# A change to a kernel

A Trainium2 kernel in Tile. Each change is traced through the code before it is run; then its result is given, and at the end why.

## The inputs

From the reference program:

~~~python
D_MODEL = 1024
BATCH = 1
SEQ = 1024
DEPTH = 1
CHUNK = 64
Q_BLOCK = 128
A_HEADS = 8
A_HEAD_DIM = 64
A_WIDTH = A_HEADS * A_HEAD_DIM
IDX_HEADS = 8
IDX_DIM = 64
TOPK_MAX = 256
REL_BUCKETS = 32
REL_MAX_DIST = 128
B_WIDTH = 512
CONV_K = 31
PLE_DIM = 256
EPS = 1e-6
IN_SIZES = (A_WIDTH, A_WIDTH, A_WIDTH, A_WIDTH,
            IDX_HEADS * IDX_DIM, IDX_DIM, IDX_HEADS,
            2 * B_WIDTH, B_WIDTH,
            D_MODEL, D_MODEL)
IN_WIDTH = 4 * A_WIDTH + IDX_HEADS * IDX_DIM + IDX_DIM + IDX_HEADS + 3 * B_WIDTH + 2 * D_MODEL
kernel_name = "hybrid_dsa_conformer_gated_block"
_first_inputs = setup_inputs
_narrow_inputs = setup_inputs
~~~

The reference program's inputs, by name, type and shape:

~~~text
x: float32 [1, 1024, 1024]
p: float32 [1, 1, 1024, 256]
norm_in_g: float32 [1, 1024]
w_in: float32 [1, 1024, 6216]
conv_w: float32 [1, 31, 1, 512]
conv_b: float32 [1, 512]
conv_ln_g: float32 [1, 512]
conv_ln_b: float32 [1, 512]
w_branch_a: float32 [1, 512, 1024]
w_branch_b: float32 [1, 512, 1024]
w_out: float32 [1, 1024, 1024]
ple_norm_g: float32 [1, 1024]
w_ple_gate: float32 [1, 1024, 1024]
w_ple_proj: float32 [1, 256, 1024]
rel_bias: float32 [32, 8]
final_norm_g: float32 [1024]
~~~

## The kernel

This version passes the check below.

~~~python
from contextlib import ExitStack
import concourse.bass as bass
import concourse.tile as tile
from concourse import mybir
from concourse._compat import with_exitstack
from concourse.masks import make_identity
F32 = mybir.dt.float32
F32R = mybir.dt.float32r
BF16 = mybir.dt.bfloat16
I32 = mybir.dt.int32
AF = mybir.ActivationFunctionType
OP = mybir.AluOpType
D = 1024
T = 1024
NK = 8
NH = 8
HD = 64
TOPK = 256
EPS = 1e-6
BIG = float(2.0 ** 100)
SENT = -3.0e38
TINY = float(2.0 ** -120)
ACT_CHAINS = ((2, 3, 4), (5, 6))
DVE_CHAINS = ((7,),)
C_Q, C_K, C_V, C_ZA, C_QI, C_KI = 0, 512, 1024, 1536, 2048, 2560
C_GA, C_GB, C_ZB, C_SA, C_SB = 2632, 3144, 3656, 4168, 5192
@with_exitstack
def hybrid_block(ctx: ExitStack, tc: tile.TileContext, x, p, norm_in_g, w_in, conv_w, conv_b,
                 conv_ln_g, conv_ln_b, w_branch_a, w_branch_b, w_out, ple_norm_g, w_ple_gate,
                 w_ple_proj, rel_bias, final_norm_g, onehot, out):
    nc = tc.nc
    def hp():
        return tc.high_priority(offset=8000)
    class Pool:
        def __init__(self, name, tags, side="left"):
            self.p = tc.alloc_tile_pool(name=name, bufs=1, side=side, reuse_waits="tile")
            self.name = name
            self.tags = {t: (words, bufs) for t, words, bufs in tags}
            self.n = 0
            for t, (words, bufs) in self.tags.items():
                self.p.tile([128, words], F32, tag=t, bufs=bufs, name=f"{name}_{t}_x")
            self.p.seal()
        def __call__(self, t, dt=F32, words=None):
            w, bufs = self.tags[t]
            n = w if words is None else words
            self.n += 1
            return self.p.tile([128, n * 2 if dt == BF16 else n], dt, tag=t, bufs=bufs,
                               name=f"{self.name}_{t}{self.n}")
        def close(self):
            self.p.release()
    pp = tc.alloc_tile_pool(name="ps", bufs=1, space=bass.MemoryType.PSUM)
    psum = pp.tile([128, 4096], F32, name="psum")
    dr = ctx.enter_context(tc.tile_pool(name="dr", bufs=1, space=bass.MemoryType.DRAM))
    def bank(b, n=512):
        return psum[:, b * 512:b * 512 + n]
    def f(ap):
        return ap.bitcast(F32)
    def k3(ap, k):
        return ap.rearrange("p (k t) -> p k t", k=k)
    d_q = dr.tile([NH, 2, HD, T], F32, name="d_q")
    d_kh = dr.tile([512, T], F32, name="d_kh")
    d_kl = dr.tile([512, T], F32, name="d_kl")
    d_za = dr.tile([512, T], F32, name="d_za")
    d_zb = dr.tile([512, T], F32, name="d_zb")
    d_sb = dr.tile([D, T], F32, name="d_sb")
    d_sa = dr.tile([D, T], F32, name="d_sa")
    d_yb = dr.tile([D, T], F32, name="d_yb")
    d_tp = dr.tile([NH, 128, 384], F32, name="d_tp")
    x2d = x.rearrange("b s d -> (b s) d")
    p2d = p.rearrange("l b s d -> (l b s) d")
    out2d = out.rearrange("b s d -> (b s) d")
    CP = Pool("c", [("c", 640, 1), ("k", 8, 1), ("t", 8, 1), ("d", 8, 1)])
    cslab = CP("c")
    cw = [0]
    def const(n):
        o = cw[0]
        cw[0] += n
        return cslab[:, o:o + n]
    ident = const(128)
    make_identity(nc, ident)
    ones = const(128)
    nc.vector.memset(ones, 1.0 / 512.0)
    gcol = const(16)
    ccol = const(4 * 34).rearrange("p (c k) -> p c k", c=4)
    nhalf = const(1)
    nc.vector.memset(nhalf, -0.5)
    rstat = const(8)
    rx = const(8)
    wtok = const(48)
    cnt = const(6)
    sgm = const(6)
    sg = const(6)
    kq = const(6)
    nk = const(6)
    ts = const(6)
    need = const(6)
    kq2 = const(6)
    mx = const(32)
    sm = const(16)
    rs = const(16)
    r2 = const(8)
    r3 = const(8)
    r2b = const(8)
    keep = CP("k").bitcast(I32)[:, 0:6]
    Tt = CP("t").bitcast(I32)[:, 0:6]
    cand = CP("d").bitcast(I32)[:, 0:6]
    WP = Pool("w", [("raw", 1024, 2), ("hi", 1024, 2), ("lo", 1024, 2)])
    SP = Pool("s", [("g", 512, 4)])
    HP = Pool("h", [("h0", 4096, 1), ("h1", 4096, 1), ("l0", 4096, 1), ("l1", 4096, 1)])
    hTh = [k3(HP(f"h{i}", F32R), NK) for i in range(2)]
    hTl = [k3(HP(f"l{i}", F32R), NK) for i in range(2)]
    MP = Pool("m", [("m", 2304, 1)], side="right")
    MK = MP("m", BF16)
    def stage(dt=F32):
        return SP("g", dt)
    XP = Pool("x", [("x", 1024, 8), ("j", 512, 1)], side="right")
    xt = [XP("x") for t in range(8)]
    jk = XP("j", BF16)
    st_g = stage()[:, 0:128]
    nc.sync.dma_start(st_g[0:8], norm_in_g.rearrange("l (k p) -> (l k) p", p=128))
    nc.sync.dma_start(st_g[8:16], ple_norm_g.rearrange("l (k p) -> (l k) p", p=128))
    for t in range(8):
        nc.sync.dma_start(xt[t], x2d[t * 128:(t + 1) * 128, :])
    aux = bank(3)
    nc.tensor.transpose(aux[:, 0:16], st_g[0:16], ident[0:16, 0:16])
    nc.vector.tensor_copy(gcol, aux[:, 0:16])
    bk = 0
    for t in range(8):
        nc.scalar.activation(jk, xt[t], AF.Square, accum_out=rstat[:, t:t + 1])
        nc.gpsimd.tensor_scalar(rx[:, t:t + 1], rstat[:, t:t + 1], 1.0 / D, EPS, OP.mult, OP.add)
        nc.gpsimd.tensor_tensor(rx[:, t:t + 1], rx[:, t:t + 1], nhalf, op=OP.pow)
    for t in range(8):
        nc.vector.tensor_scalar(xt[t], xt[t], rx[:, t:t + 1], None, OP.mult)
        if t % 4 == 3:
            for k in range(NK):
                b = bk % 8
                bk += 1
                for u in range(4):
                    nc.tensor.transpose(bank(b)[:, u * 128:(u + 1) * 128],
                                        xt[t - 3 + u][:, k * 128:(k + 1) * 128], ident)
                h_ = hTh[t // 4][:, k, :]
                l_ = hTl[t // 4][:, k, :]
                with tc.high_priority(offset=16000) if t < 4 else hp():
                    nc.scalar.activation(h_, bank(b), AF.Copy, scale=gcol[:, k:k + 1])
                    nc.vector.scalar_tensor_tensor(l_, bank(b), gcol[:, k:k + 1], f(h_), OP.mult, OP.subtract)
    XP.close()
    def wsrc(ap):
        return ap.rearrange("l (k p) c -> (l p) k c", p=128)
    wpools, wn = [WP], [0]
    def load_w(src, cols, nk_=NK, g=None, pool=None):
        if pool is None:
            wn[0] += 1
            pool = wpools[wn[0] % len(wpools)]
        w = sum(c[1] for c in cols)
        per = min(nk_, 1024 // w)
        his, los = [], []
        for a in range(0, nk_, per):
            raw = k3(pool("raw")[:, 0:per * w], per)
            hi = k3(pool("hi", F32R)[:, 0:per * w], per)
            lo = k3(pool("lo", F32R)[:, 0:per * w], per)
            o = 0
            for c0, n in cols:
                nc.sync.dma_start(raw[:, :, o:o + n], src[:, a:a + per, c0:c0 + n])
                o += n
            with hp():
                if g is None:
                    nc.scalar.copy(hi, raw)
                    nc.gpsimd.tensor_tensor(lo, raw, f(hi), op=OP.subtract)
                else:
                    for k in range(per):
                        gk = g[:, a + k:a + k + 1]
                        nc.scalar.activation(hi[:, k], raw[:, k], AF.Copy, scale=gk)
                        nc.vector.scalar_tensor_tensor(lo[:, k], raw[:, k], gk, f(hi[:, k]), OP.mult, OP.subtract)
            his += [hi[:, k] for k in range(per)]
            los += [lo[:, k] for k in range(per)]
        return his, los
    def cut(w, c0, m):
        return [(w[0][k][:, c0:c0 + m], w[1][k][:, c0:c0 + m]) for k in range(len(w[0]))]
    def hcut(t0, n):
        i, o = t0 // 512, t0 % 512
        return [(hTh[i][:, k, o:o + n], hTl[i][:, k, o:o + n]) for k in range(NK)]
    def mm3(o, Ls, Rs):
        n = len(Ls)
        for k in range(n):
            (lh, ll), (rh, rl) = Ls[k], Rs[k]
            nc.tensor.matmul(o, lh, rh, start=(k == 0), stop=False)
            nc.tensor.matmul(o, lh, rl, start=False, stop=False)
            nc.tensor.matmul(o, ll, rh, start=False, stop=(k == n - 1))
    mmb = [0]
    mbanks = [[0, 1, 2]]
    def mbank(n=512, m=128):
        b = mbanks[0][mmb[0] % len(mbanks[0])]
        mmb[0] += 1
        return psum[0:m, b * 512:b * 512 + n]
    def proj(w, c0, m, n0, n):
        o = mbank(n, m)
        mm3(o, cut(w, c0, m), hcut(n0, n))
        return o
    win = wsrc(w_in)
    WX = Pool("w3", [("raw", 1024, 2), ("hi", 1024, 2), ("lo", 1024, 2)])
    wpools.append(WX)
    UP = Pool("u", [("u", 1054, 9)])
    IP = Pool("i", [("S", 4224, 1), ("j", 512, 1), ("cs", 1024, 1), ("aj", 512, 1), ("gt", 512, 1), ("eq", 512, 1)],
              side="right")
    S = IP("S")
    wT = IP("cs")
    KH = UP("u", F32R, 1024)
    KL = UP("u", F32R, 1024)
    nblk = [128 * (i + 1) for i in range(8)]
    soff = {}
    o_ = 0
    for i in range(2, 8):
        soff[i] = o_
        o_ += nblk[i]
    w = load_w(win, [(C_KI, 72)])
    for hf in range(2):
        t0 = hf * 512
        o = proj(w, 0, 72, t0, 512)
        with hp():
            nc.scalar.copy(KH[0:64, t0:t0 + 512], o[0:64])
            nc.scalar.copy(KH[64:128, t0:t0 + 512], o[0:64])
            nc.vector.tensor_tensor(KL[0:64, t0:t0 + 512], o[0:64], f(KH[0:64, t0:t0 + 512]), op=OP.subtract)
            nc.vector.tensor_tensor(KL[64:128, t0:t0 + 512], o[0:64], f(KH[0:64, t0:t0 + 512]), op=OP.subtract)
            nc.scalar.copy(wT[0:8, t0:t0 + 512], o[64:72])
    for i in range(2, 8):
        nc.tensor.transpose(aux[:, (i - 2) * 8:(i - 1) * 8], wT[0:8, i * 128:(i + 1) * 128], ident[0:8, 0:8])
    nc.vector.tensor_scalar(wtok, aux[:, 0:48], float(HD ** -0.5 * NH ** -0.5), None, OP.mult)
    for m in range(4):
        w = load_w(win, [(C_QI + 128 * m, 128)])
        qs = [UP("u", F32R, 768) for e in range(2)]
        for t0, n in ((256, 256), (512, 512)):
            o = proj(w, 0, 128, t0, n)
            c = slice(t0 - 256, t0 - 256 + n)
            with hp():
                nc.scalar.copy(qs[0][0:64, c], o[0:64])
                nc.scalar.copy(qs[1][64:128, c], o[64:128])
                nc.vector.tensor_tensor(qs[0][64:128, c], o[0:64], f(qs[0][0:64, c]), op=OP.subtract)
                nc.vector.tensor_tensor(qs[1][0:64, c], o[64:128], f(qs[1][64:128, c]), op=OP.subtract)
        for e in range(2):
            h = 2 * m + e
            for i in range(2, 8):
                n = nblk[i]
                b_ = 4 + i % 2 + 2 * (h % 2) if i < 4 else 4 + 2 * ((i + h + 1) % 2)
                d = psum[:, b_ * 512:b_ * 512 + n]
                q_ = qs[e][:, (i - 2) * 128:(i - 1) * 128]
                for c in range(0, n, 512):
                    ce = min(c + 512, n)
                    nc.tensor.matmul(d[:, c:ce], q_, KH[:, c:ce], start=True, stop=False)
                    nc.tensor.matmul(d[:, c:ce], q_, KL[:, c:ce], start=False, stop=True)
                nc.scalar.activation(d, d, AF.Relu)
                s_ = S[:, soff[i]:soff[i] + n]
                wc = wtok[:, (i - 2) * 8 + h:(i - 2) * 8 + h + 1]
                if h == 0:
                    nc.vector.tensor_scalar(s_, d, wc, None, OP.mult)
                else:
                    nc.vector.scalar_tensor_tensor(s_, d, wc, s_, OP.mult, OP.add)
    moff = [64 * i * (i + 1) for i in range(8)]
    junk = IP("j", BF16)
    for i in range(2, 8):
        nc.vector.memset(nk[0:64, i - 2:i - 1], float(nblk[i] - 64 - (TOPK - 1)))
        nc.vector.memset(nk[64:128, i - 2:i - 1], float(nblk[i] - (TOPK - 1)))
    def sblk(i):
        return S[:, soff[i]:soff[i] + nblk[i]]
    def sentinel(i):
        e = soff[i] + nblk[i]
        nc.gpsimd.memset(S[0:64, e - 64:e], SENT)
    for i in range(2, 8):
        sentinel(i)
        nc.vector.tensor_scalar(junk[:, :nblk[i]], sblk(i), 0.0, 0.0, OP.is_ge, OP.add,
                                accum_out=cnt[:, i - 2:i - 1])
    nc.vector.tensor_scalar(sgm, cnt, TOPK - 0.5, None, OP.is_ge)
    nc.vector.tensor_scalar(sg, sgm, 2.0, -1.0, OP.mult, OP.add)
    nc.vector.tensor_scalar(kq, nk, -1.0, float(TOPK), OP.mult, OP.add)
    nc.vector.tensor_tensor(kq, kq, sgm, op=OP.mult)
    nc.vector.tensor_tensor(kq, kq, nk, op=OP.add)
    for i in range(2, 8):
        nc.vector.tensor_scalar(sblk(i), sblk(i), sg[:, i - 2:i - 1], None, OP.mult)
        sentinel(i)
    nc.vector.memset(Tt, 0)
    ajunk = IP("aj", BF16)
    for i in range(2, 7):
        nc.vector.tensor_scalar(kq2[:, i - 2:i - 1], kq[:, i - 2:i - 1], 2.0, -float(nblk[i]), OP.mult, OP.add)
    for bit in range(30, -1, -1):
        for ch in ACT_CHAINS:
            c = slice(ch[0] - 2, ch[-1] - 1)
            nc.vector.tensor_scalar(cand[:, c], Tt[:, c], ((1 << bit) - 1) - (1 << 31), None, OP.bitwise_or)
            for i in ch:
                nc.scalar.activation(ajunk[:, :nblk[i]], sblk(i), AF.Sign, bias=f(cand)[:, i - 2:i - 1],
                                     accum_out=cnt[:, i - 2:i - 1])
            nc.vector.tensor_tensor(keep[:, c], cnt[:, c], kq2[:, c], op=OP.is_ge)
            nc.vector.scalar_tensor_tensor(Tt[:, c], keep[:, c], bit, Tt[:, c], OP.logical_shift_left, OP.bitwise_or)
        for ch in DVE_CHAINS:
            c = slice(ch[0] - 2, ch[-1] - 1)
            nc.vector.tensor_scalar(cand[:, c], Tt[:, c], 1 << bit, None, OP.bitwise_or)
            for i in ch:
                nc.vector.tensor_scalar(junk[:, :nblk[i]], sblk(i), f(cand)[:, i - 2:i - 1], 0.0, OP.is_ge, OP.add,
                                        accum_out=cnt[:, i - 2:i - 1])
            nc.vector.tensor_tensor(keep[:, c], cnt[:, c], kq[:, c], op=OP.is_ge)
            nc.vector.scalar_tensor_tensor(Tt[:, c], keep[:, c], bit, Tt[:, c], OP.logical_shift_left, OP.bitwise_or)
    for ch in ACT_CHAINS:
        c = slice(ch[0] - 2, ch[-1] - 1)
        for i in ch:
            nc.vector.tensor_scalar(junk[:, :nblk[i]], sblk(i), f(Tt)[:, i - 2:i - 1], 0.0, OP.is_ge, OP.add,
                                    accum_out=cnt[:, i - 2:i - 1])
        nc.vector.tensor_tensor(sgm[:, c], cnt[:, c], kq[:, c], op=OP.is_ge)
        nc.vector.tensor_scalar(kq2[:, c], f(Tt)[:, c], 1.0 - 2.0 ** -24, None, OP.mult)
        nc.vector.tensor_tensor(ts[:, c], f(Tt)[:, c], kq2[:, c], op=OP.subtract)
        nc.vector.tensor_tensor(ts[:, c], ts[:, c], sgm[:, c], op=OP.mult)
        nc.vector.tensor_tensor(f(Tt)[:, c], kq2[:, c], ts[:, c], op=OP.add)
        nc.vector.tensor_scalar(sgm[:, c], f(Tt)[:, c], TINY, None, OP.is_gt)
        nc.vector.tensor_tensor(f(Tt)[:, c], f(Tt)[:, c], sgm[:, c], op=OP.mult)
    nc.vector.tensor_tensor(ts, f(Tt), sg, op=OP.mult)
    cs = IP("cs")
    gtm = IP("gt", BF16)
    eqm = IP("eq", BF16)
    for i in range(2, 8):
        n = nblk[i]
        c1 = slice(i - 2, i - 1)
        mk = MK[:, moff[i]:moff[i] + n]
        nc.vector.tensor_scalar(sblk(i), sblk(i), sg[:, c1], None, OP.mult)
        sentinel(i)
        nc.vector.tensor_scalar(gtm[:, :n], sblk(i), ts[:, c1], 0.0, OP.is_gt, OP.add, accum_out=cnt[:, c1])
        nc.vector.tensor_scalar(eqm[:, :n], sblk(i), ts[:, c1], BIG, OP.is_equal, OP.mult)
        nc.vector.tensor_scalar(need[:, c1], cnt[:, c1], -BIG, TOPK * BIG, OP.mult, OP.add)
        nc.vector.tensor_tensor_scan(cs[:, :n], eqm[:, :n], eqm[:, :n], 0.0, OP.add, OP.max)
        nc.vector.scalar_tensor_tensor(eqm[:, :n], cs[:, :n], need[:, c1], eqm[:, :n], OP.is_le, OP.mult)
        nc.vector.scalar_tensor_tensor(mk, gtm[:, :n], BIG, eqm[:, :n], OP.mult, OP.add)
        nc.vector.tensor_scalar(mk, mk, -BIG, None, OP.add)
    for i in range(2):
        nc.gpsimd.memset(MK[:, moff[i]:moff[i] + nblk[i]], 0.0)
        nc.gpsimd.memset(MK[0:64, moff[i] + nblk[i] - 64:moff[i] + nblk[i]], -BIG)
    mbanks[0] = [0, 1, 2, 4, 5]
    U, A = [None] * 4, [None] * 4
    cv = stage()
    nc.sync.dma_start(cv[0:31], conv_w.rearrange("l k o c -> (l k o) c"))
    nc.sync.dma_start(cv[31:32], conv_b)
    nc.sync.dma_start(cv[32:33], conv_ln_g)
    nc.sync.dma_start(cv[33:34], conv_ln_b)
    for c in range(4):
        nc.tensor.transpose(aux[:, 34 * c:34 * (c + 1)], cv[0:34, 128 * c:128 * (c + 1)], ident[0:34, 0:34])
    nc.vector.tensor_copy(ccol, aux[:, 0:136].rearrange("p (c k) -> p c k", c=4))
    for c in range(4):
        wg = load_w(win, [(C_GB + 128 * c, 128)])
        wa = load_w(win, [(C_GA + 128 * c, 128)])
        U[c] = UP("u")
        nc.gpsimd.memset(U[c][:, 0:30], 0.0)
        for hf in range(2):
            og = proj(wg, 0, 128, hf * 512, 512)
            s_ = stage()
            with hp():
                nc.scalar.activation(s_, og, AF.Sigmoid)
            oa = proj(wa, 0, 128, hf * 512, 512)
            with hp():
                nc.vector.tensor_tensor(U[c][:, 30 + hf * 512:30 + hf * 512 + 512], oa, s_, op=OP.mult)
        A[c] = UP("u", words=1024)
        nc.scalar.activation(A[c], U[c][:, 0:1024], AF.Identity, bias=ccol[:, c, 31:32], scale=ccol[:, c, 0:1])
        for j in range(1, 31):
            nc.vector.scalar_tensor_tensor(A[c], U[c][:, j:j + 1024], ccol[:, c, j:j + 1], A[c], OP.mult, OP.add)
    IP.close()
    for m in range(4):
        w = load_w(win, [(C_Q + 128 * m, 128)])
        for hf in range(2):
            t0 = hf * 512
            o = proj(w, 0, 128, t0, 512)
            a_, b_ = stage(F32R), stage(F32R)
            with hp():
                nc.scalar.activation(a_, o, AF.Copy, scale=0.125)
                nc.vector.scalar_tensor_tensor(b_, o, 0.125, f(a_), OP.mult, OP.subtract)
                for e in range(2):
                    nc.sync.dma_start(d_q[2 * m + e, 0, :, t0:t0 + 512], f(a_)[64 * e:64 * e + 64])
                    nc.sync.dma_start(d_q[2 * m + e, 1, :, t0:t0 + 512], f(b_)[64 * e:64 * e + 64])
    for m in range(4):
        w = load_w(win, [(C_K + 128 * m, 128)])
        for hf in range(2):
            t0 = hf * 512
            o = proj(w, 0, 128, t0, 512)
            a_, b_ = stage(F32R), stage(F32R)
            with hp():
                nc.scalar.copy(a_, o)
                nc.vector.tensor_tensor(b_, o, f(a_), op=OP.subtract)
                nc.sync.dma_start(d_kh[128 * m:128 * (m + 1), t0:t0 + 512], f(a_))
                nc.sync.dma_start(d_kl[128 * m:128 * (m + 1), t0:t0 + 512], f(b_))
    def gate(c0, dst, n, kind):
        for m in range(n):
            w = load_w(win, [(c0 + 128 * m, 128)])
            for hf in range(2):
                o = proj(w, 0, 128, hf * 512, 512)
                s_ = stage()
                with hp():
                    if kind == "raw":
                        nc.scalar.copy(s_, o)
                    else:
                        nc.scalar.activation(s_, o, AF.Sigmoid)
                    if kind == "silu":
                        nc.vector.tensor_tensor(s_, o, s_, op=OP.mult)
                    nc.sync.dma_start(dst[128 * m:128 * (m + 1), hf * 512:hf * 512 + 512], s_)
    gate(C_ZA, d_za, 4, "silu")
    gate(C_ZB, d_zb, 4, "silu")
    gate(C_SB, d_sb, 8, "sigmoid")
    YP = Pool("y", [("y", 1024, 8)], side="right")
    ZP = Pool("z", [("z", 512, 2)])
    z = [UP("u", words=1024) for s in range(2)]
    nc.gpsimd.tensor_tensor(z[0], A[0], A[1], op=OP.add)
    nc.gpsimd.tensor_tensor(z[0], z[0], A[2], op=OP.add)
    Yh = [YP("y", F32R) for c in range(4)]
    Yl = [YP("y", F32R) for c in range(4)]
    for hf in range(2):
        sl = slice(hf * 512, hf * 512 + 512)
        st = bank(6 + hf)
        z0, z1, z2 = z[0][:, sl], z[1][:, 0:512], z[1][:, 512:1024]
        nc.vector.tensor_tensor(z0, z0, A[3][:, sl], op=OP.add)
        nc.tensor.matmul(st, ones, z0, start=True, stop=True)
        for c in range(4):
            a_ = A[c][:, sl]
            nc.vector.tensor_tensor(a_, a_, st, op=OP.subtract)
            if c == 0:
                nc.scalar.activation(z0, a_, AF.Square)
            else:
                zc = z1 if c % 2 else z2
                nc.scalar.activation(zc, a_, AF.Square)
                nc.vector.tensor_tensor(z0, z0, zc, op=OP.add)
        nc.tensor.matmul(st, ones, z0, start=True, stop=True)
        nc.vector.tensor_scalar(z0, st, EPS, None, OP.add)
        nc.scalar.activation(z0, z0, AF.Sqrt)
        nc.vector.reciprocal(z0, z0)
        for c in range(4):
            a_ = A[c][:, sl]
            zc = z1 if c % 2 else z2
            s_ = ZP("z")
            nc.sync.dma_start(s_, d_zb[128 * c:128 * (c + 1), sl])
            nc.vector.tensor_tensor(a_, a_, z0, op=OP.mult)
            nc.scalar.activation(zc, a_, AF.Sigmoid, bias=ccol[:, c, 33:34], scale=ccol[:, c, 32:33])
            nc.scalar.activation(a_, a_, AF.Identity, bias=ccol[:, c, 33:34], scale=ccol[:, c, 32:33])
            nc.gpsimd.tensor_tensor(zc, zc, s_, op=OP.mult)
            nc.vector.tensor_tensor(a_, a_, zc, op=OP.mult)
            nc.scalar.copy(Yh[c][:, sl], a_)
            nc.vector.tensor_tensor(Yl[c][:, sl], a_, f(Yh[c][:, sl]), op=OP.subtract)
    gate(C_SA, d_sa, 8, "sigmoid")
    ZP.close()
    UP.close()
    rb, rbb, oh = stage(), stage(), stage()
    nc.sync.dma_start(rb[0:32, 0:8], rel_bias)
    nc.sync.dma_start(oh[0:32, 0:384], onehot)
    for h in range(NH):
        nc.vector.tensor_copy(rbb[0:32, 0:128], rb[0:32, h:h + 1].to_broadcast([32, 128]))
        nc.tensor.matmul(aux[:, 0:384], rbb[0:32, 0:128], oh[0:32, 0:384], start=True, stop=True)
        s_ = stage()[:, 0:384]
        nc.vector.tensor_copy(s_, aux[:, 0:384])
        nc.sync.dma_start(d_tp[h], s_)
    VP = Pool("v", [("v", 8192, 1)], side="right")
    VC = VP("v", F32R).rearrange("p (t h e) -> p t h e", t=8, h=8)
    for c in range(2):
        w = load_w(win, [(C_V + 256 * c, 256)])
        for t in range(8):
            o = mbank(256)
            mm3(o, hcut(t * 128, 128), cut(w, 0, 256))
            o4 = o.rearrange("p (h e) -> p h e", h=4)
            vh = VC[:, t, 4 * c:4 * c + 4, 0:64]
            vl = VC[:, t, 4 * c:4 * c + 4, 64:128]
            with hp():
                nc.scalar.copy(vh, o4)
                nc.vector.tensor_tensor(vl, o4, f(vh), op=OP.subtract)
    wpools.pop()
    WX.close()
    HP.close()
    EP = Pool("e", [("st", 1024, 5), ("P", 1024, 6), ("pth", 512, 2), ("ptl", 512, 2), ("d0", 512, 1), ("d1", 512, 1),
                    ("tp", 256, 2), ("mt", 256, 3), ("rb", 128, 1), ("ao", 1024, 1), ("za", 512, 1)], side="right")
    QP = Pool("q", [(f"{a}{m}", 1024, 1) for m in range(4) for a in "hl"])
    AH = [QP(f"h{m}", F32R) for m in range(4)]
    AL = [QP(f"l{m}", F32R) for m in range(4)]
    PD = [EP(f"d{j}", F32R) for j in range(2)]
    for j in range(2):
        nc.gpsimd.memset(f(PD[j])[:, 0:128], 0.0)
    pieces = {640: ((0, 256), (256, 640)), 768: ((0, 256), (256, 768)), 896: ((0, 384), (384, 896)),
              1024: ((0, 512), (512, 1024))}
    LB, PTB, OB, RB = [4, 5, 6], [0, 1], 2, 7
    cb = ct = cl = 0
    for h in range(NH):
        qs, kh, kl = EP("st", F32R), EP("st", F32R), EP("st", F32R)
        nc.sync.dma_start(f(qs), d_q[h].rearrange("s d t -> (s d) t"))
        for src, dst in ((d_kh, kh), (d_kl, kl)):
            for e in range(2):
                nc.sync.dma_start(f(dst)[64 * e:64 * e + 64], src[64 * h:64 * h + 64, :])
        tp = EP("tp")
        nc.sync.dma_start(tp, bass.AP(tensor=d_tp.tensor, offset=d_tp.offset + h * 128 * 384 + 127,
                                      ap=[[383, 128], [1, 256]]))
        if h % 2 == 0:
            ao = EP("ao")
        for j in range(4):
            pb = []
            for i in (2 * j, 2 * j + 1):
                n = nblk[i]
                P = EP("P")[:, :n]
                wl = min(n, 256)
                mt = EP("mt")[:, :wl]
                nc.gpsimd.tensor_tensor(mt, MK[:, moff[i] + n - wl:moff[i] + n], tp[:, 256 - wl:256], op=OP.add)
                q_ = qs[:, i * 128:(i + 1) * 128]
                init = 3.0e38
                cm = 4 * (cb % 8)
                c3 = slice(cb % 16, cb % 16 + 1)
                cb += 1
                for a, b in pieces.get(n, ((0, n),)):
                    L = bank(LB[cl % 3], b - a)
                    cl += 1
                    nc.tensor.matmul(L, q_, kh[:, a:b], start=True, stop=False)
                    nc.tensor.matmul(L, q_, kl[:, a:b], start=False, stop=True)
                    for u, v_ in ((a, min(b, n - wl)), (max(a, n - wl), b)):
                        if v_ <= u:
                            continue
                        mk = mt[:, u - (n - wl):v_ - (n - wl)] if u >= n - wl else MK[:, moff[i] + u:moff[i] + v_]
                        acc = mx[:, cm:cm + 1]
                        cm += 1
                        nc.vector.tensor_tensor_reduce(P[:, u:v_], L[:, u - a:v_ - a], mk, scale=-1.0, scalar=init,
                                                       op0=OP.add, op1=OP.min, accum_out=acc)
                        init = acc
                nc.scalar.activation(P, P, AF.Exp, bias=init, scale=-1.0, accum_out=sm[:, c3])
                pb.append(P)
            jc = slice(256 * (j % 2), 256 * (j % 2) + 256)
            O = bank(OB)[:, jc]
            R = bank(RB)[0:64, jc]
            c2 = slice(cb % 16 - 2 if cb % 16 else 14, cb % 16 or 16)
            rb = EP("rb").rearrange("p (b e) -> p b e", b=2)
            nc.vector.reciprocal(rs[:, c2], sm[:, c2])
            nc.vector.tensor_copy(rb, rs[:, c2].unsqueeze(2).to_broadcast([128, 2, 64]))
            for e in range(2):
                nc.tensor.transpose(R[:, 128 * e:128 * e + 128], rb[:, e, :], ident)
            for g in range(j + 1):
                pt = bank(PTB[ct % 2])
                ct += 1
                if g < j:
                    dst = (EP("pth", F32R), EP("ptl", F32R))
                    for u in range(2):
                        for e in range(2):
                            nc.tensor.transpose(pt[:, 256 * u + 128 * e:256 * u + 128 * e + 128],
                                                pb[e][:, (2 * g + u) * 128:(2 * g + u + 1) * 128], ident)
                    sl = slice(0, 512)
                    kts = ((2 * g, 0), (2 * g + 1, 256))
                else:
                    dst = PD
                    nc.tensor.transpose(pt[:, 128:256], pb[1][:, (2 * g + 1) * 128:(2 * g + 2) * 128], ident)
                    nc.tensor.transpose(pt[:, 256:384], pb[0][:, 2 * g * 128:(2 * g + 1) * 128], ident)
                    nc.tensor.transpose(pt[:, 384:512], pb[1][:, 2 * g * 128:(2 * g + 1) * 128], ident)
                    sl = slice(128, 512)
                    kts = ((2 * g, 256), (2 * g + 1, 0))
                nc.scalar.copy(dst[0][:, sl], pt[:, sl])
                nc.vector.tensor_tensor(dst[1][:, sl], pt[:, sl], f(dst[0][:, sl]), op=OP.subtract)
                for kt, c in kts:
                    for s in range(2):
                        nc.tensor.matmul(O, VC[:, kt, h, :], dst[s][:, c:c + 256],
                                         start=(g == 0 and kt == 2 * g and s == 0),
                                         stop=(g == j and kt == 2 * g + 1 and s == 1))
            ar = ao[64 * (h % 2):64 * (h % 2) + 64, 256 * j:256 * j + 256]
            nc.scalar.copy(ar, O[64:128])
            nc.vector.tensor_tensor(ar, O[0:64], ar, op=OP.add)
            nc.vector.tensor_tensor(ar, R, ar, op=OP.mult)
            if j % 2 == 1:
                cols = slice(512 * (j // 2), 512 * (j // 2) + 512)
                if h % 2 == 1:
                    r_ = slice(64 * (h - 1), 64 * (h + 1))
                    za = EP("za")
                    nc.sync.dma_start(za, d_za[r_, cols])
                    a_, b_ = AH[h // 2][:, cols], AL[h // 2][:, cols]
                    nc.gpsimd.tensor_tensor(ao[:, cols], ao[:, cols], za, op=OP.mult)
                    nc.scalar.copy(a_, ao[:, cols])
                    nc.gpsimd.tensor_tensor(b_, ao[:, cols], f(a_), op=OP.subtract)
    mbanks[0] = [3]
    wbb = wsrc(w_branch_b)
    for m in range(8):
        wb = load_w(wbb, [(128 * m, 128)], 4)
        for hf in range(2):
            sl = slice(hf * 512, hf * 512 + 512)
            s_ = stage()
            nc.sync.dma_start(s_, d_sb[128 * m:128 * (m + 1), sl])
            o = mbank()
            mm3(o, cut(wb, 0, 128), [(Yh[k][:, sl], Yl[k][:, sl]) for k in range(4)])
            with hp():
                nc.vector.tensor_tensor(s_, o, s_, op=OP.mult)
                nc.sync.dma_start(d_yb[128 * m:128 * (m + 1), sl], s_)
    EP.close()
    VP.close()
    YP.close()
    MP.close()
    FP = Pool("f", [("sa", 1024, 4), ("yb", 1024, 4)])
    GP = Pool("g", [(a, 4096, 1) for a in ("h0", "h1", "l0", "l1")], side="right")
    Mh = [k3(GP(f"h{i}", F32R), NK) for i in range(2)]
    Ml = [k3(GP(f"l{i}", F32R), NK) for i in range(2)]
    W2 = Pool("w2", [("raw", 1024, 2), ("hi", 1024, 4), ("lo", 1024, 4)], side="right")
    wba = wsrc(w_branch_a)
    fb = 0
    for m in range(8):
        if m % 2 == 0:
            wa = load_w(wba, [(128 * m, 256)], 4)
        sa, yb = FP("sa"), FP("yb")
        nc.sync.dma_start(sa, d_sa[128 * m:128 * (m + 1), :])
        nc.sync.dma_start(yb, d_yb[128 * m:128 * (m + 1), :])
        for hf in range(2):
            sl = slice(hf * 512, hf * 512 + 512)
            o = bank(fb % 8)
            fb += 1
            mm3(o, cut(wa, 128 * (m % 2), 128), [(AH[k][:, sl], AL[k][:, sl]) for k in range(4)])
            with hp():
                nc.vector.tensor_tensor(sa[:, sl], o, sa[:, sl], op=OP.mult)
                nc.vector.tensor_tensor(sa[:, sl], sa[:, sl], yb[:, sl], op=OP.add)
                nc.scalar.copy(Mh[hf][:, m, :], sa[:, sl])
                nc.vector.tensor_tensor(Ml[hf][:, m, :], sa[:, sl], f(Mh[hf][:, m, :]), op=OP.subtract)
    FP.close()
    QP.close()
    def mcut(t):
        tt = slice((t % 4) * 128, (t % 4) * 128 + 128)
        return [(Mh[t // 4][:, k, tt], Ml[t // 4][:, k, tt]) for k in range(NK)]
    OPL = Pool("o", [("x2", 8192, 1), ("j", 512, 1), ("ph", 2048, 1), ("pl", 2048, 1), ("fg", 1024, 1)])
    X2 = OPL("x2").rearrange("p (t c) -> p t c", t=8)
    for t in range(8):
        nc.sync.dma_start(X2[:, t], x2d[t * 128:(t + 1) * 128, :])
    jk2 = OPL("j", BF16)
    wo = wsrc(w_out)
    eb = 0
    for c in range(4):
        w = load_w(wo, [(256 * c, 256)], pool=W2)
        for t in range(8):
            o = bank(eb % 6, 256)
            eb += 1
            mm3(o, mcut(t), cut(w, 0, 256))
            xs = X2[:, t, 256 * c:256 * c + 256]
            with hp():
                nc.vector.tensor_tensor(xs, o, xs, op=OP.add)
            if c == 3:
                nc.scalar.activation(jk2, X2[:, t], AF.Square, accum_out=rstat[:, t:t + 1])
                nc.gpsimd.tensor_scalar(r2[:, t:t + 1], rstat[:, t:t + 1], 1.0 / D, EPS, OP.mult, OP.add)
                nc.gpsimd.tensor_tensor(r2[:, t:t + 1], r2[:, t:t + 1], nhalf, op=OP.pow)
                tt = slice((t % 4) * 128, (t % 4) * 128 + 128)
                for a in range(2):
                    pt = bank(6 + a)
                    for k in range(4):
                        nc.tensor.transpose(pt[:, k * 128:(k + 1) * 128],
                                            X2[:, t, (4 * a + k) * 128:(4 * a + k + 1) * 128], ident)
                    pt4 = k3(pt, 4)
                    kk = slice(4 * a, 4 * a + 4)
                    h_, l_ = Mh[t // 4][:, kk, tt], Ml[t // 4][:, kk, tt]
                    nc.scalar.copy(h_, pt4)
                    nc.vector.tensor_tensor(l_, pt4, f(h_), op=OP.subtract)
    PH = k3(OPL("ph", F32R), 2)
    PL = k3(OPL("pl", F32R), 2)
    for a in range(2):
        pr = [k3(stage(), 2) for u in range(2)]
        for u in range(2):
            r0 = 512 * a + 256 * u
            nc.sync.dma_start(pr[u], p2d[r0:r0 + 256].rearrange("(t p) c -> p t c", p=128))
        for k in range(2):
            pt = bank(6 + k)
            for u in range(4):
                nc.tensor.transpose(pt[:, u * 128:(u + 1) * 128], pr[u // 2][:, u % 2, k * 128:(k + 1) * 128], ident)
            sl = slice(a * 512, a * 512 + 512)
            nc.scalar.copy(PH[:, k, sl], pt)
            nc.vector.tensor_tensor(PL[:, k, sl], pt, f(PH[:, k, sl]), op=OP.subtract)
    FG = OPL("fg")
    nc.sync.dma_start(FG, bass.AP(tensor=final_norm_g.tensor, offset=final_norm_g.offset, ap=[[0, 128], [1, D]]))
    wgt = wsrc(w_ple_gate)
    wpj = wsrc(w_ple_proj)
    def final(t):
        for a in (0, 512):
            o_ = X2[:, t, a:a + 512]
            nc.vector.scalar_tensor_tensor(o_, o_, r3[:, t:t + 1], FG[:, a:a + 512], OP.mult, OP.mult)
            nc.sync.dma_start(out2d[t * 128:(t + 1) * 128, a:a + 512], o_)
    for c in range(4):
        w = load_w(wgt, [(256 * c, 256)], NK, gcol[:, 8:16], W2)
        we = load_w(wpj, [(256 * c, 256)], 2)
        for t in range(8):
            tt = slice(t * 128, (t + 1) * 128)
            oe = bank(eb % 8, 256)
            o = bank((eb + 1) % 8, 256)
            eb += 2
            mm3(oe, [(PH[:, k, tt], PL[:, k, tt]) for k in range(2)],
                cut(we, 0, 256))
            mm3(o, mcut(t), cut(w, 0, 256))
            s_ = stage()[:, 0:256]
            xs = X2[:, t, 256 * c:256 * c + 256]
            with hp():
                nc.scalar.activation(s_, o, AF.Sigmoid, scale=r2[:, t:t + 1])
                nc.vector.tensor_tensor(s_, oe, s_, op=OP.mult)
                nc.vector.tensor_tensor(xs, xs, s_, op=OP.add)
            t1 = slice(t, t + 1)
            if c == 2:
                nc.scalar.activation(jk2[:, 0:768], X2[:, t, 0:768], AF.Square, accum_out=rstat[:, t1])
                nc.gpsimd.tensor_scalar(r2b[:, t1], rstat[:, t1], 1.0 / D, EPS, OP.mult, OP.add)
            if c == 3:
                nc.scalar.activation(jk2[:, 0:256], xs, AF.Square, accum_out=rx[:, t1])
                nc.gpsimd.tensor_scalar(r3[:, t1], rx[:, t1], 1.0 / D, r2b[:, t1], OP.mult, OP.add)
                nc.gpsimd.tensor_tensor(r3[:, t1], r3[:, t1], nhalf, op=OP.pow)
                if t >= 2:
                    final(t - 2)
    for t in (6, 7):
        final(t)
    OPL.close()
    W2.close()
    GP.close()
    SP.close()
    WP.close()
    CP.close()
    pp.release()
_INS = ['x', 'p', 'norm_in_g', 'w_in', 'conv_w', 'conv_b', 'conv_ln_g', 'conv_ln_b', 'w_branch_a', 'w_branch_b',
        'w_out', 'ple_norm_g', 'w_ple_gate', 'w_ple_proj', 'rel_bias', 'final_norm_g']
_OUTS = [((1, 1024, 1024), 'float32')]
def _bucket(n):
    if n < 8:
        return n
    for b, e in ((8, 12), (9, 16), (10, 23), (11, 32), (12, 46), (13, 64), (14, 91)):
        if n < e:
            return b
    return 15
def _onehot():
    import numpy as _np
    o = _np.zeros((32, 384), _np.float32)
    for j in range(384):
        rel = j - 255
        o[_bucket(abs(rel)) + (16 if rel > 0 else 0), j] += 1.0
        o[15, j] -= 1.0
    return o
def kernel(**inputs):
    import numpy as _np
    import concourse.bacc as _bacc
    import concourse.tile as _tile
    from concourse import mybir as _mybir
    from concourse.bass_utils import run_bass_kernel_spmd as _run
    nc = _bacc.Bacc("TRN2", target_bir_lowering=False, num_devices=1)
    arrays, args = {}, []
    host = {n: _np.ascontiguousarray(inputs[n]) for n in _INS}
    host['onehot'] = _onehot()
    for name, a in host.items():
        arrays[f"in_{name}_dram"] = a
        args.append(nc.dram_tensor(f"in_{name}_dram", a.shape, _mybir.dt.from_np(a.dtype), kind="ExternalInput").ap())
    for i, (shape, dtype) in enumerate(_OUTS):
        dt = _mybir.dt.from_np(_np.dtype(dtype))
        args.append(nc.dram_tensor(f"out_{i}_dram", shape, dt, kind="ExternalOutput").ap())
    with _tile.TileContext(nc) as tc:
        hybrid_block(tc, *args)
    r = _run(nc, [arrays], core_ids=[0])
    return r.results[0]["out_0_dram"]
~~~

## The check

Each version is built for the chip and then run in the instruction-level simulator with its race detector on. The run must end, and the outputs must be finite and agree with the reference within bounds. A version can fail by a data race, a semaphore race, a deadlock, NaN or inf, wrong values, a read of memory that it has not written, or a refusal by the build. The simulator fills memory that was never written with NaN and refuses most reads of bytes that still belong to an earlier tile. Tile gives a tile its slot at its first write; tiles of one tag take their slots in the order in which the code first writes them, while other ready work may be reordered; a deadlock over slots is found when the kernel is built. The race detector takes semaphore waits and drains, with what follows from them, as order. Queue order serves between TensorE's matmuls and transposes, except in the row-tile case below; on another engine it does not order a compute instruction's write after an earlier compute instruction's read, whatever the distance. It also counts as data races, when nothing orders them, two engines on one PSUM bank and 32-partition quadrant, reads included; two matmuls from different row tiles of one tiling mode into one bank and quadrant; and two Pool instructions in which different Q7 cores both read or both write the same 16 partitions, the cores being counted from each operand's start partition. A wait on an engine's compute instruction covers its earlier compute instructions. Most reads of SBUF or PSUM bytes last written under another tensor's name are refused, padding included.

## Change 1, to the kernel above

~~~diff
--- before.py
+++ after.py
@@ -111,8 +111,10 @@
     hTl = [k3(HP(f"l{i}", F32R), NK) for i in range(2)]
     MP = Pool("m", [("m", 2304, 1)], side="right")
     MK = MP("m", BF16)
+    spools, sn = [SP], [0]
     def stage(dt=F32):
-        return SP("g", dt)
+        sn[0] += 1
+        return spools[1 if len(spools) > 1 and sn[0] % 3 == 0 else 0]("g", dt)
     XP = Pool("x", [("x", 1024, 8), ("j", 512, 1)], side="right")
     xt = [XP("x") for t in range(8)]
     jk = XP("j", BF16)
@@ -199,6 +201,8 @@
     win = wsrc(w_in)
     WX = Pool("w3", [("raw", 1024, 2), ("hi", 1024, 2), ("lo", 1024, 2)])
     wpools.append(WX)
+    SX = Pool("sx", [("g", 512, 2)])
+    spools.append(SX)
     UP = Pool("u", [("u", 1054, 9)])
     IP = Pool("i", [("S", 4224, 1), ("j", 512, 1), ("cs", 1024, 1), ("aj", 512, 1), ("gt", 512, 1), ("eq", 512, 1)],
               side="right")
@@ -380,25 +384,19 @@
                 nc.vector.tensor_tensor(b_, o, f(a_), op=OP.subtract)
                 nc.sync.dma_start(d_kh[128 * m:128 * (m + 1), t0:t0 + 512], f(a_))
                 nc.sync.dma_start(d_kl[128 * m:128 * (m + 1), t0:t0 + 512], f(b_))
-    def gate(c0, dst, n, kind):
+    def gate(c0, dst, n, func):
         for m in range(n):
             w = load_w(win, [(c0 + 128 * m, 128)])
             for hf in range(2):
                 o = proj(w, 0, 128, hf * 512, 512)
                 s_ = stage()
                 with hp():
-                    if kind == "raw":
-                        nc.scalar.copy(s_, o)
-                    else:
-                        nc.scalar.activation(s_, o, AF.Sigmoid)
-                    if kind == "silu":
-                        nc.vector.tensor_tensor(s_, o, s_, op=OP.mult)
+                    nc.scalar.activation(s_, o, func)
                     nc.sync.dma_start(dst[128 * m:128 * (m + 1), hf * 512:hf * 512 + 512], s_)
-    gate(C_ZA, d_za, 4, "silu")
-    gate(C_ZB, d_zb, 4, "silu")
-    gate(C_SB, d_sb, 8, "sigmoid")
+    gate(C_ZA, d_za, 4, AF.Silu)
+    gate(C_ZB, d_zb, 4, AF.Silu)
+    gate(C_SB, d_sb, 8, AF.Sigmoid)
     YP = Pool("y", [("y", 1024, 8)], side="right")
-    ZP = Pool("z", [("z", 512, 2)])
     z = [UP("u", words=1024) for s in range(2)]
     nc.gpsimd.tensor_tensor(z[0], A[0], A[1], op=OP.add)
     nc.gpsimd.tensor_tensor(z[0], z[0], A[2], op=OP.add)
@@ -426,8 +424,10 @@
         for c in range(4):
             a_ = A[c][:, sl]
             zc = z1 if c % 2 else z2
-            s_ = ZP("z")
-            nc.sync.dma_start(s_, d_zb[128 * c:128 * (c + 1), sl])
+            if c % 2 == 0:
+                zb = k3(UP("u", words=1024), 2)
+                nc.sync.dma_start(zb, d_zb[128 * c:128 * (c + 2), sl].rearrange("(c p) s -> p c s", p=128))
+            s_ = zb[:, c % 2, :]
             nc.vector.tensor_tensor(a_, a_, z0, op=OP.mult)
             nc.scalar.activation(zc, a_, AF.Sigmoid, bias=ccol[:, c, 33:34], scale=ccol[:, c, 32:33])
             nc.scalar.activation(a_, a_, AF.Identity, bias=ccol[:, c, 33:34], scale=ccol[:, c, 32:33])
@@ -435,8 +435,7 @@
             nc.vector.tensor_tensor(a_, a_, zc, op=OP.mult)
             nc.scalar.copy(Yh[c][:, sl], a_)
             nc.vector.tensor_tensor(Yl[c][:, sl], a_, f(Yh[c][:, sl]), op=OP.subtract)
-    gate(C_SA, d_sa, 8, "sigmoid")
-    ZP.close()
+    gate(C_SA, d_sa, 8, AF.Sigmoid)
     UP.close()
     rb, rbb, oh = stage(), stage(), stage()
     nc.sync.dma_start(rb[0:32, 0:8], rel_bias)
@@ -460,6 +459,8 @@
             with hp():
                 nc.scalar.copy(vh, o4)
                 nc.vector.tensor_tensor(vl, o4, f(vh), op=OP.subtract)
+    spools.pop()
+    SX.close()
     wpools.pop()
     WX.close()
     HP.close()
~~~

### Trace

1. Hunks in order.
 - `stage()` becomes a counter `sn` with a choice between `spools[0]` (SP, tag `g`, 4 slots) and `spools[1]` on every third call, once a second pool exists.
 - A new pool `SX = Pool("sx", [("g", 512, 2)])` goes on the left between WX and UP and is appended to `spools`.
 - `gate` takes an activation function; the DVE multiply and the raw branch go; za and zb use `AF.Silu`; ZP (2 × 512 words) goes.
 - The zb load becomes one DMA per pair of channel blocks into a `UP("u", words=1024)` tile seen as [128, 2, 512].
 - `gate(C_SA, ...)` takes `AF.Sigmoid`; `ZP.close()` goes.
 - `spools.pop()` and `SX.close()` come before `WX.close()`.

2. Space, in words per partition. Left while UP is open: 664 (c) + 6144 (w) + 2048 (s) + 16384 (h) + 6144 (w3) + 1024 (sx) + 9486 (u) = 41894. With IP, the right side is 2304 + 7296 = 9600, total 51494 words = 205976 bytes. With YP the right side is 2304 + 8192 = 10496, total 52390 words = 209560 bytes. Padding a u tile from 4216 to 4224 bytes adds 72, giving 209632. The Trainium skill's SBUF page gives 224 KiB less a 16 KiB descriptor scratch, about 208 KiB, so about 3,200 bytes remain. The old peak was the same sum, with ZP's 1024 words in place of SX's. After `UP.close()`, VP makes the right 18688 and the left is 32408: 51096 words, 204384 bytes. Each stage fits.

3. Pool order on the left: c, w, s, h, w3, sx, u. Closes run u, sx, w3, h, which is last in, first out. `spools.pop()` precedes `SX.close()`, and `len(spools) > 1` then fails, so every later `stage()` returns an SP tile. Tile names are `sx_g1` against `s_g1`, with no clash; pool `g` (GP) has tags h0 to l1.

4. Is any SX tile touched after the close? Counting calls: st_g is 1, taken while `spools` has one entry; cv is 2 (SP). The convolution takes 3 to 10, with 3, 6, 9 in SX. q takes 11 to 26, k 27 to 42, za 43 to 50, zb 51 to 58, sb 59 to 74, sa 75 to 90. Then rb 91, rbb 92, oh 93, and the eight bias tiles 94 to 101. Call 93 is divisible by 3, so oh lives in SX. Its last reader is the h = 7 matmul, ahead of the close in the code. Tile records releases from all accessors, so successors in that space wait for it.

5. Can the split tag deadlock? In the bias loop, SX holds oh and one other slot: 96 takes it, 99 takes it again after 96's DMA to `d_tp[h]`. SP holds rb and rbb, leaving two for 94, 95, 97, 98, 100, 101. First writes within SP are rb (DMA), rbb (copy at h = 0), then 94; code order agrees. In q, pair (11, 12) is SP, SX; (13, 14) is SP, SP; (15, 16) is SX, SP. Each tile of a pair is freed by its own DMAs, a_ also only once b_ is written from it, and b_ needs only its a_ and the bank o, both earlier. The held tiles leave slots for the later ones that their last readers need, so no cycle forms.

6. The larger doubt: the u tag has 9 slots and gains four tiles. Code order of first writes: KH, KL, eight qs tiles, then U0, A0 through U3, A3, z0, z1, then four zb. Were slots handed out by strict rotation, zb0 would be tile 21, landing on A0's slot, and A0 is read after zb0 arrives: a hang. Does the allocator rotate? Tile 10 (qs, m = 3, e = 1) would by rotation take KH's slot, while the matmuls reading tile 10 also read KH. That would already hang in the version that passes, and Tile allocates from a free pool. So rotation is excluded.

7. Free slots at zb0. A0 to A3 and z0, z1 hold six. U0 to U3 are dead once the thirty taps of their channel are done, and no tap waits on z or zb. Three slots are therefore obtainable. zb0 (hf 0, c 0), zb1 (hf 0, c 2), zb2 (hf 1, c 0) take them; zb3 takes zb0's slot after the gpsimd multiply at hf 0, c = 1. z1's first write is the Square at c = 1 of the statistics loop, ahead of zb0 in the code and needing no zb.

8. Who writes zb's bytes? For c = 0 the source is `d_zb[0:256, sl]` rearranged to [128, 2, 512] with channel block `c` outer and p inner, so slot 0 holds rows 0 to 127 and slot 1 rows 128 to 255. For c = 2 it is rows 256 to 511. `s_ = zb[:, c % 2, :]` matches c in both. `zb` is bound at even c and used at c + 1 before rebinding. All 1024 words are written before any read, under the tile's own name. The destination steps partitions in dim 0 only, as the skill's DMA rules ask. The DRAM reads depend on the gate stores to `d_zb`, a tracked DRAM tile; a read over two m blocks waits for both stores of that column half.

9. The multiply `nc.gpsimd.tensor_tensor(zc, zc, s_)` keeps its operands in SBUF, 128 partitions each, start 0, so each Q7 core keeps its own partitions. Its order against the DMA and against ScalarE's writes to zc comes from Tile's tracking.

10. `nc.scalar.activation(s_, o, func)` reads PSUM, writes fp32 SBUF, which ScalarE may do. The removed DVE step computed o · sigmoid(o); Silu is that function. Its removal takes one reader off the bank; the next `proj` into that bank then needs only ScalarE's completion. The store follows the activation by RAW on s_. The skill's ScalarE page lists `Silu` among the functions. It does not give Silu's ULP budget, nor do the printed lines show how the simulator evaluates it; a table fit's error on a gate would be small. Table switching costs time only.

11. Unchanged calls: `gate(C_SB, ..., AF.Sigmoid)` and `gate(C_SA, ...)` match the old sigmoid branch. `"raw"` had no caller.

12. Forecast: no fault stands. The riskiest new access is the zb tile in the u tag, closed by the four dead U tiles and the free-pool allocation that tile 10 beside KH already requires. The remaining uncertainty is the simulator's `Silu`. A pass is expected.

Verdict before the run: it passes the check (chance of passing: 77 in 100).

### Result

The version passed the check.

## Why change 1 passed

A near version deadlocked:

~~~text
DeadlockException: Deadlock detected!
Tile u_u24_3641 (needed by I-3642, InstDMACopy from kernel.py::430) is waiting for a slot of tag 'u' of pool 'u' (bufs=9); all of that tag's slots are held by u_u12_1600, u_u14_1748, u_u16_1896, u_u18_2044, u_u19_3585, u_u20_3586, u_u21_3614, u_u22_3623, u_u23_3632.
Tile w_hi74_6543 (needed by I-6546, InstTensorCopy from kernel.py::169) is waiting for a slot of tag 'hi' of pool 'w' (bufs=2); all of that tag's slots are held by w_hi68_4227, w_hi71_4233.
Tile w_raw79_6618 (needed by I-6621, InstDMACopy from kernel.py::165) is waiting for a slot of tag 'raw' of pool 'w' (bufs=2); all of that tag's slots are held by w_raw73_6542, w_raw76_6580.
[cut]
~~~

From that version to this one:

~~~diff
--- before.py
+++ after.py
@@ -403,5 +403,4 @@
     Yh = [YP("y", F32R) for c in range(4)]
     Yl = [YP("y", F32R) for c in range(4)]
-    zb = [None] * 4
     for hf in range(2):
         sl = slice(hf * 512, hf * 512 + 512)
@@ -426,8 +425,8 @@
             a_ = A[c][:, sl]
             zc = z1 if c % 2 else z2
-            if hf == 0:
-                zb[c] = UP("u", words=1024)
-                nc.sync.dma_start(zb[c], d_zb[128 * c:128 * (c + 1), :])
-            s_ = zb[c][:, sl]
+            if c % 2 == 0:
+                zb = k3(UP("u", words=1024), 2)
+                nc.sync.dma_start(zb, d_zb[128 * c:128 * (c + 2), sl].rearrange("(c p) s -> p c s", p=128))
+            s_ = zb[:, c % 2, :]
             nc.vector.tensor_tensor(a_, a_, z0, op=OP.mult)
             nc.scalar.activation(zc, a_, AF.Sigmoid, bias=ccol[:, c, 33:34], scale=ccol[:, c, 32:33])
~~~

The tightest place is tag `u`, which has 9 slots. While the loop over `hf` runs, A0 to A3 and `z[0]`, `z[1]` stay live, because the second half still reads them. That is six slots, leaving three for zb.

This version writes `zb = k3(UP("u", words=1024), 2)` when `c % 2 == 0`, so one tile carries two channel blocks of one half. Its last reader is the gpsimd multiply at odd `c` in the same half. Four such tiles are made in all, and the fourth can take the slot of one already finished.

The near version made `zb[c] = UP("u", words=1024)` for each of four channels when `hf == 0`, and read `zb[c][:, sl]` again in the second half. None could be released during the first half: 6 + 4 = 10 tiles for 9 slots. Its message fits. u12, u14, u16 and u18 are A0 to A3, u19 and u20 are z, u21 to u23 are three zb, and u24 is the fourth, wanted by an `InstDMACopy`. The `w_hi74` and `w_raw79` waits are likely downstream.

The deciding rule, that a slot is freed only when all of its tile's readers are done, fits the message, which lists the tiles that still hold the slots.

The trace in hindsight. The forecast was right, and steps 6 and 7 decided it: six held slots, three free, and zb3 reusing the slot that the multiply at `hf` 0, `c` = 1 gives back. Step 2 misnames the old peak: the attention stage, which the change leaves alone, takes more, 17048 words on the left and 35968 on the right, 53016 words or 212064 bytes, so the tightest margin is about 800 bytes; its conclusion that each stage fits stands. The recount agrees: tile 21 − 9 = 12 is A0, 52390 words are 209560 bytes, and call 93 is oh.

Step 6 inferred free-pool allocation from the passing kernel's qs tiles; the message supports it, since u12 and u21, nine apart, both hold slots, which strict rotation over 9 slots would not allow. Step 10 left open how the simulator evaluates `Silu`; the pass settles that within the check's bounds, while accuracy on the chip is not run.

To carry over. When loads move into a tag shared with long-lived tiles, count the tiles live at once, including those that a later pass of an outer loop reads again, against the tag's slots.
